# A change to a kernel

A Trainium2 kernel in Tile for eight cores. Each change is traced through the code before it is run; then its result is given, and at the end why.

## The inputs

From the reference program:

~~~python
D_MODEL = 2048
BATCH = 1
SEQ = 256
DEPTH = 2
N_A_LAYERS = DEPTH // 2
N_B_LAYERS = DEPTH - N_A_LAYERS
CONV_WIDTH = 31
HEAD_DIM = 128
N_HEADS = D_MODEL // HEAD_DIM
N_KV_HEADS = 4
GROUP = N_HEADS // N_KV_HEADS
WINDOWS = (128, 512, 2048)
DILATIONS = (1, 4, 16)
BLOCK = 128
PAD_UNIT = math.lcm(*DILATIONS) * BLOCK
ROPE_THETA = 500000.0
ROT_DIM = HEAD_DIM // 4
D_FF = 4 * D_MODEL
NORM_EPS = 1e-6
LN_EPS = 1e-5
kernel_name = "yoco_conformer_dilated_hybrid"
_drawn_inputs = setup_float32
def setup_float32(seed: int = 0) -> dict:
    key = jax.random.key(0)
    ks = jax.random.split(key, 20)
    D = D_MODEL
    f32 = jnp.float32
    def nrm(k, shape, scale):
        return jax.random.normal(k, shape, f32) * scale
    return {
        "x": nrm(ks[0], (BATCH, SEQ, D), 1.0),
        "norm_mix": 1.0 + nrm(ks[1], (DEPTH, D), 0.01),
        "norm_mlp": 1.0 + nrm(ks[2], (DEPTH, D), 0.01),
        "conv_w_in": nrm(ks[3], (N_A_LAYERS, D, 2 * D), D ** -0.5),
        "conv_b_in": nrm(ks[4], (N_A_LAYERS, 2 * D), 0.02),
        "conv_w_dw": nrm(ks[5], (N_A_LAYERS, CONV_WIDTH, D), CONV_WIDTH ** -0.5),
        "conv_b_dw": nrm(ks[6], (N_A_LAYERS, D), 0.02),
        "conv_ln_g": 1.0 + nrm(ks[7], (N_A_LAYERS, D), 0.01),
        "conv_ln_b": nrm(ks[8], (N_A_LAYERS, D), 0.02),
        "conv_w_out": nrm(ks[9], (N_A_LAYERS, D, D), D ** -0.5),
        "conv_b_out": nrm(ks[10], (N_A_LAYERS, D), 0.02),
        "kv_norm": 1.0 + nrm(ks[11], (D,), 0.01),
        "w_kv": nrm(ks[12], (D, 2 * N_KV_HEADS * HEAD_DIM), D ** -0.5),
        "attn_w_q": nrm(ks[13], (N_B_LAYERS, D, N_HEADS * HEAD_DIM), D ** -0.5),
        "attn_w_o": nrm(ks[14], (N_B_LAYERS, N_HEADS * HEAD_DIM, D), (N_HEADS * HEAD_DIM) ** -0.5),
        "mlp_w_in": nrm(ks[15], (DEPTH, D, D_FF), D ** -0.5),
        "mlp_w_out": nrm(ks[16], (DEPTH, D_FF, D), D_FF ** -0.5),
        "final_norm": 1.0 + nrm(ks[17], (D,), 0.01),
    }
def setup_float32(seed=0):
    import zlib
    import numpy as np
    out = dict(_drawn_inputs(seed))
    spreads = {}
    factors = {'norm_mix': 8.0,
     'norm_mlp': 5.094,
     'conv_b_in': 4.06,
     'conv_ln_g': 7.894,
     'conv_ln_b': 4.591,
     'conv_b_out': 2.69,
     'kv_norm': 34.566,
     'final_norm': 32.13,
     'conv_b_dw': 4.216}
    for name, (base, spread) in spreads.items():
        noise = np.random.default_rng([zlib.crc32(name.encode()), seed]).standard_normal(out[name].shape)
        drawn = base * np.exp(spread * noise) if base else spread * noise
        out[name] = __import__('jax').numpy.asarray(drawn.astype(out[name].dtype))
    for name, factor in factors.items():
        out[name] = (out[name] * factor).astype(out[name].dtype)
    return out
def setup_inputs():
    return {k: jnp.asarray(v).astype(jnp.bfloat16) for k, v in setup_float32(0).items()}
~~~

## The kernel

This version passes the check below.

~~~python
import math
import numpy as np
import concourse.bass as bass
from concourse import mybir
BF = mybir.dt.bfloat16
F16 = mybir.dt.float16
F32 = mybir.dt.float32
I32 = mybir.dt.int32
ACT = mybir.ActivationFunctionType
OP = mybir.AluOpType
AX = mybir.AxisListType
ALL = ("core_a", "core_b", "hbm")
EPS = 1e-6
LN_EPS = 1e-5
SYNC = mybir.DependencyInfo(mybir.DependencyClass.Sync, mybir.DependencyReason.DATA)
def input_shard_spec():
    return {
        "conv_w_dw": (None, None, ALL),
        "conv_b_dw": (None, ALL),
        "conv_ln_g": (None, ALL),
        "conv_ln_b": (None, ALL),
        "conv_w_out": (None, None, ALL),
        "conv_b_out": (None, ALL),
        "norm_mlp": (None, ALL),
        "final_norm": (ALL,),
        "attn_w_q": (None, None, ALL),
        "attn_w_o": (None, None, ALL),
        "mlp_w_in": (None, None, ALL),
        "mlp_w_out": (None, ALL, None),
    }
def _bf16(a):
    import ml_dtypes
    return a.astype(ml_dtypes.bfloat16)
def _mask_table():
    q = np.arange(256)
    d = q[:, None] - q[None, :]
    cnt = ((d >= 0) & (d <= 128)).astype(np.float64)
    cnt += ((d >= 0) & (d % 4 == 0)) + 0.0
    cnt += ((d >= 0) & (d % 16 == 0)) + 0.0
    add = np.where(cnt > 0, np.log(np.maximum(cnt, 1)) * math.sqrt(128.0), -1e30).astype(np.float32)
    t = np.zeros((128, 384), np.float32)
    t[:, 0:128] = add[0:128, 0:128]
    t[:, 128:384] = add[128:256, :]
    hi = _bf16(t)
    lo = _bf16(np.where(t < -1e29, 0.0, t - hi.astype(np.float32)))
    return np.concatenate([hi, lo], axis=1)
def _rope_table():
    t = np.zeros((128, 128), np.float32)
    inv = 500000.0 ** (-np.arange(0, 32, 2, dtype=np.float32) / 32)
    ang = np.arange(256, dtype=np.float32)[:, None] * inv[None, :].astype(np.float32)
    c, s = np.cos(ang), np.sin(ang)
    for h in range(2):
        ch, sh = c[128 * h: 128 * h + 128], s[128 * h: 128 * h + 128]
        t[:, 64 * h: 64 * h + 64] = np.concatenate([ch, ch, -sh, sh], axis=1)
    return t
def kernel(tc, ins, outs):
    nc = tc.nc
    G = [list(range(8))]
    out = outs[0]
    PE = mybir.EngineType.PE
    pid = nc.partition_id()
    from contextlib import ExitStack
    with ExitStack() as st:
        cp = st.enter_context(tc.sbuf_pool(name="const", bufs=1))
        wp = st.enter_context(tc.sbuf_pool(name="wts", bufs=1))
        mp = st.enter_context(tc.sbuf_pool(name="mlpw", bufs=3))
        rp = st.enter_context(tc.sbuf_pool(name="recv", bufs=1))
        kp = st.enter_context(tc.sbuf_pool(name="work", bufs=2))
        pm = st.enter_context(tc.psum_pool(name="pm", bufs=5))
        pt = st.enter_context(tc.psum_pool(name="pt", bufs=3))
        st.enter_context(tc.manual_schedule())
        window = []
        def load(dst, src_):
            i = nc.sync.dma_start(out=dst, in_=src_)
            window.append(i)
            depth = 4 if len(window) <= 12 else 6
            if len(window) > depth:
                tc.add_manual_dep(i.ins, window[-1 - depth].ins.name, SYNC, reason="pace the weight loads")
        def rows(v, n):
            return v.rearrange("(t p) -> t p", p=128)
        early = mp.tile([128, 16384], BF, name="mw", tag="mw")
        xs = [early[:, 2048 * h: 2048 * h + 2048] for h in range(2)]
        xT = early[:, 4096:8192].bitcast(F16).rearrange("p (k t) -> p k t", k=16)
        def load_x(h):
            for c in range(2):
                if (h, c) == (0, 1):
                    nc.gpsimd.dma_start(out=xs[0][:, 1024:2048], in_=ins["x"][0, 0:128, 1024:2048])
                    continue
                load(xs[h][:, 1024 * c: 1024 * c + 1024], ins["x"][0, 128 * h: 128 * h + 128, 1024 * c: 1024 * c + 1024])
        load_x(0)
        wci = wp.tile([128, 16, 2, 256], BF, name="wci", tag="wci")
        src = ins["conv_w_in"][0, :, :].rearrange("(k p) (two r c) -> p k two r c", p=128, two=2, r=8)
        for q in range(4):
            for two in (1, 0):
                load(wci[:, 4 * q: 4 * q + 4, two, :], src[:, 4 * q: 4 * q + 4, two, bass.ds(pid, 1), :])
        load_x(1)
        xown = cp.tile([128, 2, 256], BF, name="xown")
        load(xown[:], ins["x"][0, :, :].rearrange("(h p) c -> p h c", p=128)[:, :, bass.ds(pid * 256, 256)])
        def load_cols(w, ap):
            for k in range(0, 16, 2):
                load(w[:, k: k + 2, :], ap[128 * k: 128 * k + 256, :].rearrange("(k p) c -> p k c", p=128))
        def load_in(l):
            w = mp.tile([128, 16, 1024], BF, name="mw", tag="mw")
            for c in range(4):
                for k in range(0, 16, 2):
                    load(w[:, k: k + 2, 256 * c: 256 * c + 256],
                         ins["mlp_w_in"][l, 128 * k: 128 * k + 256, 256 * c: 256 * c + 256].rearrange("(k p) c -> p k c", p=128))
            return w
        def load_out(l):
            w = mp.tile([128, 8, 2048], BF, name="mw", tag="mw")
            for k in range(8):
                for c in range(4):
                    load(w[:, k, 512 * c: 512 * c + 512], ins["mlp_w_out"][l, 128 * k: 128 * k + 128, 512 * c: 512 * c + 512])
            return w
        wco = wp.tile([128, 16, 256], BF, name="wco", tag="wco")
        load_cols(wco, ins["conv_w_out"][0, :, :])
        win0 = load_in(0)
        wout0 = load_out(0)
        cmask = nc.inline_tensor(_mask_table(), name="cmask")
        msk = cp.tile([128, 768], BF, name="msk")
        load(msk[:], cmask[:, :])
        crope = nc.inline_tensor(_rope_table(), name="crope")
        rope = cp.tile([128, 128], F32, name="rope")
        load(rope[:], crope[:, :])
        blank = early[:, 12288:12800]
        nc.vector.memset(blank, 0.0)
        warm_bank = pt.tile([128, 512], F32, name="warm", tag="ptr")
        def warm(n, cols=512):
            for _ in range(n):
                nc.tensor.matmul(warm_bank[:, 0:cols], lhsT=blank[:, 0:128], rhs=blank[:, 0:cols], start=True, stop=True)
        warm(8)
        cid = nc.inline_tensor(_bf16(np.eye(128, dtype=np.float32)), name="cid")
        idb = cp.tile([128, 128], BF, name="idb")
        nc.scalar.dma_start(out=idb[:], in_=cid[:, :])
        nc.scalar.preload_act_table(ACT.Sigmoid)
        colsA = cp.tile([16, 128], BF, name="colsA")
        nc.scalar.dma_start(out=colsA[:], in_=rows(ins["norm_mix"][0, :], 16))
        dwr = cp.tile([32, 256], BF, name="dwr")
        nc.vector.memset(dwr[:], 0.0)
        nc.scalar.dma_start(out=dwr[0:31, :], in_=ins["conv_w_dw"][0, :, :])
        colsB = cp.tile([16, 128], BF, name="colsB")
        nc.vector.memset(colsB[:], 0.0)
        nc.gpsimd.dma_start(out=colsB[4:6, :], in_=rows(ins["conv_ln_g"][0, :], 2))
        nc.gpsimd.dma_start(out=colsB[6:8, :], in_=rows(ins["conv_ln_b"][0, :], 2))
        nc.gpsimd.dma_start(out=colsB[8:10, :], in_=rows(ins["norm_mlp"][0, :], 2))
        nc.gpsimd.dma_start(out=colsB[10:12, :], in_=rows(ins["norm_mlp"][1, :], 2))
        nc.gpsimd.dma_start(
            out=colsB[0:4, :],
            in_=ins["conv_b_in"][0, :].rearrange("(two r t p) -> r two t p", two=2, r=8, p=128)[bass.ds(pid, 1), :, :, :])
        brow = cp.tile([1, 2, 256], BF, name="brow")
        nc.gpsimd.dma_start(out=brow[0:1, 0, :], in_=ins["conv_b_dw"][0:1, :])
        nc.gpsimd.dma_start(out=brow[0:1, 1, :], in_=ins["conv_b_out"][0:1, :])
        idh = cp.tile([128, 128], F16, name="idh")
        nc.vector.tensor_copy(out=idh[:], in_=idb[:])
        idf = cp.tile([128, 128], F32, name="idf")
        nc.vector.tensor_copy(out=idf[:], in_=idb[:])
        eps = cp.tile([128, 1], F32, name="eps")
        nc.vector.memset(eps[:], EPS)
        ones = cp.tile([1, 128], BF, name="ones")
        nc.vector.memset(ones[:], 1.0)
        u = cp.tile([128, 2, 288], F16, name="u")
        nc.vector.memset(u[:, :, 0:32], 0.0)
        recv_tiles = []
        def recv(shape, name, dt=F16):
            t = rp.tile(shape, dt, name=name)
            recv_tiles.append(t)
            return t
        yr = [[[recv([128, 8, 128], f"yr{b}{h}{t}") for t in range(2)] for h in range(2)] for b in range(2)]
        art = [[recv([128, 2, 8, 64], f"ar{h}{t}") for t in range(2)] for h in range(2)]
        ar = [[art[h][c // 2][:, c % 2, :, :] for c in range(4)] for h in range(2)]
        orr = [[art[h][t][:].rearrange("p c r f -> p (c r f)").rearrange("p (r a) -> p r a", r=8) for t in range(2)] for h in range(2)]
        sr = [[recv([128, 8, 4 if i == 0 else 3 if (h, i) == (1, 4) else 2], f"sr{h}_{i}", F32) for i in range(5)] for h in range(2)]
        res = [cp.tile([128, 256], F32, name=f"res{h}") for h in range(2)]
        NS = 60
        cc = st.enter_context(tc.collective(replica_groups=G, shared_outs=[t[:] for t in recv_tiles], sems=NS))
        nsem = [0]
        def allgather(dst, src_):
            s = cc.sems[nsem[0]]
            nsem[0] += 1
            inc = cc.remote_dma_broadcast_einops(dst, src_, remote_sem=s, repeat="R p a -> S p R a")
            cc.wait_inc(s, inc, acquire=[dst])
        def allgather2(dst, src_, dst2, src2):
            s = cc.sems[nsem[0]]
            nsem[0] += 1
            inc = cc.remote_dma_broadcast_einops(dst, src_, remote_sem=s, repeat="R p a -> S p R a")
            inc += cc.remote_dma_broadcast_einops(dst2, src2, remote_sem=s, repeat="R p a -> S p R a")
            cc.wait_inc(s, inc, acquire=[dst, dst2])
        def alltoall(dst, src_):
            s = cc.sems[nsem[0]]
            nsem[0] += 1
            inc = cc.remote_dma_broadcast_einops(dst, src_, remote_sem=s, rearrange="R p S f -> S p R f")
            cc.wait_inc(s, inc, acquire=[dst])
        def mm(o, l, r, a, b):
            nc.tensor.matmul(o, lhsT=l, rhs=r, start=a, stop=b)
        def inv_sqrt(w, between=None):
            y = kp.tile([128, 1], F32, name="nwt")
            t = kp.tile([128, 1], F32, name="nwt2")
            nc.vector.tensor_scalar(out=y[:].bitcast(I32), in0=w[:].bitcast(I32), scalar1=-0.5,
                                    scalar2=float(0x5F3759DF - 2 ** 30), op0=OP.mult, op1=OP.add)
            between and between()
            for c in (3.0, 12.0):
                nc.vector.scalar_tensor_tensor(out=t[:], in0=w[:], scalar=y[:], in1=y[:], op0=OP.mult, op1=OP.mult)
                between and between()
                nc.vector.scalar_tensor_tensor(out=y[:], in0=t[:], scalar=c, in1=y[:], op0=OP.add, op1=OP.mult)
                between and between()
            return y
        def rms16(sum_ap, between=None):
            w = kp.tile([128, 1], F32, name="rstd")
            nc.vector.tensor_scalar(out=w[:], in0=sum_ap, scalar1=-1.0 / 2048, scalar2=EPS, op0=OP.mult, op1=OP.subtract)
            between and between()
            return inv_sqrt(w, between)
        scale = [None, None]
        def set_scale(h, n16):
            s = cp.tile([128, 2], F32, name=f"scale{h}", tag=f"scale{h}", bufs=3)
            nc.vector.tensor_scalar(out=s[:, 0:1], in0=n16[:], scalar1=0.0625, scalar2=1.0, op0=OP.mult, op1=OP.min)
            nc.vector.reciprocal(out=s[:, 1:2], in_=s[:, 0:1])
            scale[h] = s
        def row_of(col):
            p = pt.tile([128, 128], F32, name="prow", tag="ptr")
            mm(p[:], col.broadcast_to([128, 128]), idf[:], True, True)
            r = kp.tile([128, 128], F32, name="rowb", bufs=3)
            nc.scalar.activation(out=r[:], in_=p[:], func=ACT.Copy)
            return r
        def cols_of(raw, n, name):
            p = pt.tile([128, n], BF, name="pcol", tag="ptr")
            nc.tensor.transpose(p[:], raw[:], idb[0:n, 0:n])
            c = cp.tile([128, n], F32, name=name)
            nc.vector.tensor_copy(out=c[:], in_=p[:])
            return c
        gx = cols_of(colsA, 16, "gx")
        dwc = cp.tile([128, 2, 32], F32, name="dwc")
        diag = wp.tile([128, 2, 31, 128], BF, name="diag", tag="diag")
        def diags(t, taps, eng="v"):
            for tap in taps:
                o, col = diag[:, t, tap, :], dwc[:, t, tap: tap + 1]
                if eng == "a":
                    nc.scalar.activation(out=o, in_=idb[:], func=ACT.Copy, scale=col)
                else:
                    e = nc.vector if eng == "v" else nc.gpsimd
                    e.tensor_scalar(out=o, in0=idb[:], scalar1=col, scalar2=None, op0=OP.mult)
        def transpose_x(h, k):
            p = pt.tile([128, 4, 128], BF, name="ptx", tag="ptr")
            for j in range(4):
                nc.tensor.transpose(p[:, j, :], xs[h][:, 128 * (k + j): 128 * (k + j) + 128], idb[:])
            for j in range(4):
                dst, col = xT[:, k + j, 128 * h: 128 * h + 128], gx[:, k + j: k + j + 1]
                if k % 8:
                    nc.scalar.activation(out=dst, in_=p[:, j, :], func=ACT.Copy, scale=col)
                else:
                    nc.vector.tensor_scalar(out=dst, in0=p[:, j, :], scalar1=col, scalar2=None, op0=OP.mult)
        def x_square(h):
            ssx = kp.tile([128, 2], F32, name="ssx")
            for c in range(2):
                sqx = early[:, 8192 + 2048 * h + 1024 * c: 9216 + 2048 * h + 1024 * c]
                nc.scalar.activation(out=sqx, in_=xs[h][:, 1024 * c: 1024 * c + 1024], func=ACT.Square,
                                     scale=1.0 / math.sqrt(2048.0), accum_out=ssx[:, c: c + 1])
            return ssx
        rx_steps, rxs = {}, {}
        def x_rstd_steps(h, ssx):
            w = kp.tile([128, 1], F32, name="rstd")
            nc.vector.scalar_tensor_tensor(out=w[:], in0=ssx[:, 0:1], scalar=-1.0, in1=ssx[:, 1:2], op0=OP.mult, op1=OP.subtract)
            yield
            nc.vector.tensor_scalar(out=w[:], in0=w[:], scalar1=EPS, scalar2=None, op0=OP.subtract)
            yield
            y = kp.tile([128, 1], F32, name="nwt")
            t = kp.tile([128, 1], F32, name="nwt2")
            nc.vector.tensor_scalar(out=y[:].bitcast(I32), in0=w[:].bitcast(I32), scalar1=-0.5,
                                    scalar2=float(0x5F3759DF - 2 ** 30), op0=OP.mult, op1=OP.add)
            yield
            for c in (3.0, 12.0):
                nc.vector.scalar_tensor_tensor(out=t[:], in0=w[:], scalar=y[:], in1=y[:], op0=OP.mult, op1=OP.mult)
                yield
                nc.vector.scalar_tensor_tensor(out=y[:], in0=t[:], scalar=c, in1=y[:], op0=OP.add, op1=OP.mult)
                yield
            rxs[h] = kp.tile([128, 1], F32, name="ratio")
            nc.vector.tensor_scalar(out=rxs[h][:], in0=y[:], scalar1=0.0625, scalar2=None, op0=OP.mult)
            yield
            set_scale(h, y)
            yield
        KORD = list(range(0, 16, 2)) + list(range(1, 16, 2))
        SC = 1.0 / math.sqrt(128.0)
        kT = cp.tile([128, 256], F16, name="kT")
        vv = cp.tile([128, 2, 128], F16, name="vv")
        def ktile(buf, k):
            return buf[k % 2][:, k // 2, :]
        def glu(h, t, pa, pg, row):
            g = kp.tile([128, 128], F32, name="gl", tag="gl", bufs=6)
            nc.vector.tensor_tensor(out=g[:], in0=pg, in1=row[:], op=OP.mult)
            nc.scalar.activation(out=g[:], in_=g[:], func=ACT.Sigmoid, bias=cb[:, 2 + t: 3 + t])
            a = kp.tile([128, 128], F32, name="al", tag="gl", bufs=6)
            nc.vector.tensor_tensor(out=a[:], in0=pa, in1=row[:], op=OP.mult)
            return lambda: nc.vector.scalar_tensor_tensor(out=u[:, t, 32 + 128 * h: 160 + 128 * h], in0=a[:], scalar=cb[:, t: t + 1],
                                                          in1=g[:], op0=OP.add, op1=OP.mult)
        def norm_scale(h, t):
            y = kp.tile([128, 128], F16, name="y16", bufs=3)
            nc.vector.tensor_scalar(out=y[:], in0=res[h][:, 128 * t: 128 * t + 128], scalar1=scale[h][:, 0:1], scalar2=None, op0=OP.mult)
            return y
        def norm_pay(y, t, gain):
            q = pt.tile([128, 128], F16, name="ptr", tag="ptr")
            nc.tensor.transpose(q[:], y[:], idh[:])
            pay = kp.tile([128, 128], F16, name="pay", tag="pay", bufs=4)
            if gain is None:
                nc.vector.tensor_copy(out=pay[:], in_=q[:])
            else:
                nc.vector.tensor_scalar(out=pay[:], in0=q[:], scalar1=gain[:, t: t + 1], scalar2=None, op0=OP.mult)
            return pay
        def square_sum(h, t, ss):
            sq = kp.tile([128, 128], F32, name="sq", tag="gl", bufs=6)
            nc.scalar.activation(out=sq[:], in_=res[h][:, 128 * t: 128 * t + 128], func=ACT.Square, accum_out=ss[:, t: t + 1])
        def norm_ratio(h, i):
            tot = kp.tile([128, 1], F32, name="tot")
            nc.vector.tensor_reduce(out=tot[:], in_=sr[h][i][:, :, 0:2], axis=AX.XY, op=OP.add)
            n16 = rms16(tot[:])
            rc = kp.tile([128, 1], F32, name="ratio")
            nc.vector.tensor_scalar(out=rc[:], in0=n16[:], scalar1=scale[h][:, 1:2], scalar2=0.0625, op0=OP.mult, op1=OP.mult)
            set_scale(h, n16)
            return rc
        def bank():
            return pm.tile([128, 512], F32, name="pmm", tag="pmm")
        def conv(h, between=None):
            if h == 0:
                ssx = x_square(0)
                for k in range(0, 16, 4):
                    transpose_x(0, k)
                yield
                for _ in x_rstd_steps(0, ssx):
                    between()
                rx = rxs[0]
                yield
                pu = [bank() for _ in range(4)]
                for q in range(3):
                    for m in (2, 3, 0, 1):
                        for k in range(4 * q, 4 * q + 4):
                            mm(pu[m][:, 0:128], wci[:, k, m // 2, 128 * (m % 2): 128 * (m % 2) + 128], xT[:, k, 0:128], k == 0, False)
                yield
                for t in range(2):
                    for m in (2 + t, t):
                        for k in range(12, 16):
                            mm(pu[m][:, 0:128], wci[:, k, m // 2, 128 * t: 128 * t + 128], xT[:, k, 0:128], False, k == 15)
                    if t == 0:
                        row = row_of(rx[:])
                    glu(0, t, pu[t][:, 0:128], pu[2 + t][:, 0:128], row)()
            else:
                ssx = x_square(1)
                yield
                rx_steps[1] = x_rstd_steps(1, ssx)
                transpose_x(1, 0)
                transpose_x(1, 4)
                transpose_x(1, 8)
                transpose_x(1, 12)
                yield
                ps = []
                for t in range(2):
                    p = bank()
                    for two in (1, 0):
                        for k in range(16):
                            mm(p[:, 128 * two: 128 * two + 128], wci[:, k, two, 128 * t: 128 * t + 128], xT[:, k, 128:256], k == 0, k == 15)
                        if two == 0 or t:
                            yield
                    ps.append(p)
                for _ in rx_steps[1]:
                    pass
                row = row_of(rxs[1][:])
                fins = [glu(1, t, ps[t][:, 0:128], ps[t][:, 128:256], row) for t in range(2)]
                for fin in fins:
                    fin()
            yield
            ps = [bank() for _ in range(2)]
            ss = kp.tile([128, 4], F32, name="ss4")
            for t in range(2):
                o = ps[t][:, 0:128]
                mm(o, ones[:], brow[0:1, 0, 128 * t: 128 * t + 128], True, False)
                for tap in range(31):
                    if tap == 16:
                        yield
                    s0 = 128 * h + tap + 2
                    mm(o, u[:, t, s0: s0 + 128], diag[:, t, tap, :], False, tap == 30)
                yield
                nc.vector.tensor_reduce(out=ss[:, t: t + 1], in_=o, axis=AX.X, op=OP.add)
                sq = kp.tile([128, 128], F32, name="sq", tag="gl", bufs=6)
                nc.scalar.activation(out=sq[:], in_=o, func=ACT.Square, scale=math.sqrt(2048.0), accum_out=ss[:, 2 + t: 3 + t])
                if t:
                    allgather(sr[h][0][:], ss[:])
                    yield
            def other():
                if h == 0:
                    next(rx_steps[1], None)
            tot = kp.tile([128, 2], F32, name="tot2")
            nc.vector.tensor_reduce(out=tot[:], in_=sr[h][0][:].rearrange("p r (j t) -> p j r t", j=2), axis=AX.XY, op=OP.add)
            other()
            w = kp.tile([128, 1], F32, name="rstd")
            nc.vector.scalar_tensor_tensor(out=w[:], in0=tot[:, 0:1], scalar=tot[:, 0:1], in1=tot[:, 1:2], op0=OP.mult, op1=OP.subtract)
            other()
            nc.vector.tensor_scalar(out=w[:], in0=w[:], scalar1=0.0, scalar2=LN_EPS * 2048.0 * 2048.0, op0=OP.min, op1=OP.subtract)
            mu = kp.tile([128, 1], F32, name="mu")
            nc.vector.tensor_scalar(out=mu[:], in0=tot[:, 0:1], scalar1=1.0 / 2048, scalar2=None, op0=OP.mult)
            r = inv_sqrt(w, other)
            nmr = kp.tile([128, 1], F32, name="nmr")
            nc.vector.scalar_tensor_tensor(out=nmr[:], in0=mu[:], scalar=-1.0, in1=r[:], op0=OP.mult, op1=OP.mult)
            zs = [kp.tile([128, 128], F16, name="z", bufs=4) for _ in range(2)]
            nc.vector.tensor_scalar(out=zs[0][:], in0=ps[0][:, 0:128], scalar1=mu[:], scalar2=r[:], op0=OP.subtract, op1=OP.mult)
            nc.scalar.activation(out=zs[1][:], in_=ps[1][:, 0:128], func=ACT.Identity, scale=r[:], bias=nmr[:])
            yield
            vs = []
            for t in range(2):
                q = pt.tile([128, 128], F16, name="ptr", tag="ptr")
                nc.tensor.transpose(q[:], zs[t][:], idh[:])
                v = kp.tile([128, 128], F32, name="al", tag="gl", bufs=6)
                if t:
                    nc.scalar.activation(out=v[:], in_=q[:], func=ACT.Identity, scale=lng[:, 1:2], bias=cb[:, 7:8])
                else:
                    nc.vector.tensor_scalar(out=v[:], in0=q[:], scalar1=lng[:, 0:1], scalar2=cb[:, 6:7], op0=OP.mult, op1=OP.add)
                sv = kp.tile([128, 128], F32, name="gl", tag="gl", bufs=6)
                vs.append((v, sv))
            for v, sv in vs:
                nc.scalar.activation(out=sv[:], in_=v[:], func=ACT.Sigmoid)
            for t in range(2):
                pay = kp.tile([128, 128], F16, name="pay", tag="pay", bufs=4)
                nc.vector.tensor_tensor(out=pay[:], in0=vs[t][0][:], in1=vs[t][1][:], op=OP.mult)
                allgather(yr[0][h][t][:], pay[:])
            yield
            yield from proj_norm(h, 1, yr[0][h], wco, brow[0:1, 1, :], xown[:, h, :], cb[:, 8:10], yr[1][h])
        def proj_norm(h, i, buf, w, bias_row, old, gain, dst):
            p = bank()
            if bias_row is not None:
                mm(p[:, 0:256], ones[:], bias_row, True, False)
            for n, k in enumerate(KORD):
                mm(p[:, 0:256], ktile(buf, k), w[:, k, :], n == 0 and bias_row is None, n == 15)
            ss = kp.tile([128, 2], F32, name="ss2")
            for t in range(2):
                cs = slice(128 * t, 128 * t + 128)
                nc.vector.tensor_tensor(out=res[h][:, cs], in0=p[:, cs], in1=old[:, cs], op=OP.add)
            ys = [norm_scale(h, t) for t in range(2)]
            for t in range(2):
                square_sum(h, t, ss)
            yield
            pays = [norm_pay(ys[t], t, gain) for t in range(2)]
            allgather(dst[0][:], pays[0][:])
            allgather2(dst[1][:], pays[1][:], sr[h][i][:], ss[:])
            yield
        def mlp(h, i, win, wout, buf, last):
            hid = kp.tile([128, 8, 128], F16, name="hid")
            def relu_square(g, p):
                rl = kp.tile([128, 4, 128], F32, name="rl", tag="f2k", bufs=2)
                nc.vector.scalar_tensor_tensor(out=rl[:], in0=p, scalar=0.0, in1=row[:].unsqueeze(1).broadcast_to([128, 4, 128]),
                                               op0=OP.max, op1=OP.mult)
                nc.scalar.activation(out=hid[:, 4 * g: 4 * g + 4, :], in_=rl[:], func=ACT.Square, scale=0.25)
            pbs = []
            for f in range(8):
                if f % 4 == 0:
                    pbs.append(bank()[:].rearrange("p (m t) -> p m t", m=4))
                for n, k in enumerate(KORD):
                    mm(pbs[-1][:, f % 4, :], win[:, k, 128 * f: 128 * f + 128], ktile(buf, k), n == 0, n == 15)
                if f == 3:
                    rc = norm_ratio(h, i)
                if f == 5:
                    row = row_of(rc[:])
                    relu_square(0, pbs[0])
                if f == 7:
                    relu_square(1, pbs[1])
                yield
            part = kp.tile([128, 4, 8, 64], F16, name="part", tag="part")
            ss = kp.tile([128, 3], F32, name="ss3") if last and h else kp.tile([128, 2], F32, name="ss2")
            def wk(k, c, s0, s1):
                return wout[:, k, :].rearrange("p (s c) -> p s c", s=8)[:, s0: s1, 64 * c: 64 * c + 64]
            def reduce(c):
                red = kp.tile([128, 64], F32, name="red")
                nc.vector.tensor_reduce(out=red[:], in_=ar[h][c].rearrange("p r c -> p c r"), axis=AX.X, op=OP.add)
                rs = res[h][:, 64 * c: 64 * c + 64]
                nc.vector.tensor_tensor(out=rs, in0=rs, in1=red[:], op=OP.add)
            def send(t):
                if last:
                    cs = slice(128 * t, 128 * t + 128)
                    f = kp.tile([128, 128], BF, name="fin", bufs=4)
                    nc.vector.tensor_tensor(out=f[:], in0=res[h][:, cs], in1=gfin[:, cs], op=OP.mult)
                    square_sum(h, t, ss)
                    if t:
                        allgather(sr[h][4][:], ss[:])
                    allgather(yr[0][h][t][:].bitcast(BF), f[:])
                else:
                    pay = norm_pay(norm_scale(h, t), t, None)
                    square_sum(h, t, ss)
                    if t:
                        allgather2(yr[0][h][1][:], pay[:], sr[h][2][:], ss[:])
                    else:
                        allgather(yr[0][h][0][:], pay[:])
            early_k = 2 if h == 0 and not last else 0
            outb = [None] * 5
            def out_mm(c, ks):
                for k in ks:
                    if k == 0:
                        outb[c] = bank()[:, 0: 512 if c < 3 else 256].rearrange("p (s c) -> p s c", c=64)
                    w = wk(k, c, 0, 8) if c < 3 else wk(k, 3, 4 * (c - 3), 4 * (c - 3) + 4)
                    mm(outb[c], hid[:, k, :], w, k == 0, k == 7)
            for c in range(early_k):
                out_mm(c, range(4))
                yield
            for c in range(3):
                if c >= early_k:
                    out_mm(c, range(4))
                    yield
                out_mm(c, range(4, 8))
                p = outb[c]
                nc.scalar.activation(out=part[:, c, :, :], in_=p, func=ACT.Copy, scale=16.0)
                alltoall(ar[h][c], part[:, c, :, :])
                if c:
                    reduce(c - 1)
                yield
            for half in range(2):
                out_mm(3 + half, range(8))
                p = outb[3 + half]
                dst = part[:, 3, 4 * half: 4 * half + 4, :]
                if half:
                    nc.scalar.activation(out=dst, in_=p, func=ACT.Copy, scale=16.0)
                    alltoall(ar[h][3], part[:, 3, :, :])
                    send(0)
                    reduce(2)
                    yield
                else:
                    nc.vector.tensor_scalar(out=dst, in0=p, scalar1=16.0, scalar2=None, op0=OP.mult)
                    yield
            if last and h:
                cs = slice(128, 192)
                f = kp.tile([128, 128], BF, name="fin", bufs=4)
                nc.vector.tensor_tensor(out=f[:, 0:64], in0=res[h][:, cs], in1=gfin[:, cs], op=OP.mult)
                sq = kp.tile([128, 128], F32, name="sq", tag="gl", bufs=6)
                nc.scalar.activation(out=sq[:, 0:64], in_=res[h][:, cs], func=ACT.Square, accum_out=ss[:, 1:2])
                allgather(yr[0][h][1][:, :, 0:64].bitcast(BF), f[:, 0:64])
                cs = slice(192, 256)
                banks = [bank() for _ in range(2)]
                for b in banks:
                    mm(b[:, 0:64], idf[:], res[h][:, cs], True, False)
                for b in banks:
                    for r in range(8):
                        mm(b[:, 0:64], idh[:], ar[h][3][:, r, :], False, r == 7)
                nc.scalar.activation(out=sq[:, 64:128], in_=banks[0][:, 0:64], func=ACT.Square, accum_out=ss[:, 2:3])
                nc.vector.tensor_tensor(out=f[:, 64:128], in0=banks[1][:, 0:64], in1=gfin[:, cs], op=OP.mult)
                allgather(sr[h][4][:], ss[:])
                allgather(yr[0][h][1][:, :, 64:128].bitcast(BF), f[:, 64:128])
            else:
                reduce(3)
                send(1)
            yield
        def attn(h):
            rc = norm_ratio(h, 2)
            cs = kp.tile([128, 64], F32, name="cs")
            nc.vector.tensor_scalar(out=cs[:], in0=rope[:, 64 * h: 64 * h + 64], scalar1=rc[:], scalar2=None, op0=OP.mult)
            p = bank()
            for n, k in enumerate(KORD):
                mm(p[:], ktile(yr[0][h], k), wqkv[:, k, :], n == 0, n == 15)
                if n == 7:
                    yield
            nk = 128 * (h + 1)
            m0 = 0 if h == 0 else 128
            psb = bank()
            ps = psb[:].rearrange("p (j k) -> p j k", j=2)
            for part_ in range(2):
                mm(ps[:, :, 0:nk], idb[:], msk[:, 384 * part_ + m0: 384 * part_ + m0 + nk].unsqueeze(1).broadcast_to([128, 2, nk]),
                   part_ == 0, False)
            qf = kp.tile([128, 512], F32, name="qf", tag="f2k", bufs=2)
            nc.scalar.activation(out=qf[:], in_=p[:], func=ACT.Copy)
            pv = qf[:, 0:384].rearrange("p (n d) -> p n d", n=3)
            qk = kp.tile([128, 3, 128], F16, name="qk")
            def table(a, b):
                return cs[:, a: b].unsqueeze(1).broadcast_to([128, 3, b - a])
            ta = kp.tile([128, 3, 32], F32, name="ta")
            tb = kp.tile([128, 3, 32], F32, name="tb")
            nc.scalar.activation(out=qk[:, :, 32:128], in_=pv[:, :, 32:128], func=ACT.Copy, scale=rc[:])
            nc.vector.tensor_tensor(out=ta[:], in0=pv[:, :, 0:32], in1=table(0, 32), op=OP.mult)
            nc.vector.tensor_tensor(out=tb[:, :, 0:16], in0=pv[:, :, 16:32], in1=table(32, 48), op=OP.mult)
            nc.vector.tensor_tensor(out=tb[:, :, 16:32], in0=pv[:, :, 0:16], in1=table(48, 64), op=OP.mult)
            nc.vector.tensor_tensor(out=qk[:, :, 0:32], in0=ta[:], in1=tb[:], op=OP.add)
            nc.scalar.activation(out=vv[:, h, :], in_=qf[:, 384:512], func=ACT.Copy, scale=rc[:])
            yield
            pk = pt.tile([128, 128], F16, name="pk", tag="ptr")
            nc.tensor.transpose(pk[:], qk[:, 2, :], idh[:])
            pq = pt.tile([128, 2, 128], F16, name="pq", tag="ptr")
            for j in range(2):
                nc.tensor.transpose(pq[:, j, :], qk[:, j, :], idh[:])
            qT = kp.tile([128, 2, 128], F16, name="qT")
            nc.scalar.activation(out=kT[:, 128 * h: 128 * h + 128], in_=pk[:], func=ACT.Copy)
            nc.vector.tensor_copy(out=qT[:], in_=pq[:])
            yield
            for j in range(2):
                mm(ps[:, j, 0:nk], qT[:, j, :], kT[:, 0:nk], False, j == 1)
            nm = kp.tile([128, 2], F32, name="nm")
            nc.vector.tensor_reduce(out=nm[:], in_=ps[:, :, 0:nk], axis=AX.X, op=OP.max)
            nc.vector.tensor_scalar(out=nm[:], in0=nm[:], scalar1=-SC, scalar2=None, op0=OP.mult)
            pe = kp.tile([128, 2, 256], F16, name="pe")
            ls = [kp.tile([128, 1], F32, name=f"ls{j}") for j in range(2)]
            pn = kp.tile([128, 2, 256], F16, name="pn", bufs=1)
            for j in range(2):
                nc.scalar.activation(out=pe[:, j, 0:nk], in_=ps[:, j, 0:nk], func=ACT.Exp, scale=SC, bias=nm[:, j: j + 1],
                                     accum_out=ls[j][:])
                nc.vector.reciprocal(out=ls[j][:], in_=ls[j][:])
                nc.vector.tensor_scalar(out=pn[:, j, 0:nk], in0=pe[:, j, 0:nk], scalar1=ls[j][:], scalar2=None, op0=OP.mult)
            yield
            pT = [kp.tile([128, 2, 128], F16, name=f"pT{j}") for j in range(2)]
            for j in range(2):
                pp = pt.tile([128, 2, 128], F16, name="pp", tag="ptr")
                for b in range(h + 1):
                    nc.tensor.transpose(pp[:, b, :], pn[:, j, 128 * b: 128 * b + 128], idh[:])
                if j:
                    nc.scalar.activation(out=pT[j][:, 0: h + 1, :], in_=pp[:, 0: h + 1, :], func=ACT.Copy)
                else:
                    nc.vector.tensor_copy(out=pT[j][:, 0: h + 1, :], in_=pp[:, 0: h + 1, :])
            yield
            for j in range(2):
                o = pt.tile([128, 128], F32, name="po", tag="ptr")
                for b in range(h + 1):
                    mm(o[:], vv[:, b, :], pT[j][:, b, :], b == 0, b == h)
                pay = kp.tile([128, 128], F16, name="pay", tag="pay", bufs=4)
                if j:
                    nc.scalar.activation(out=pay[:], in_=o[:], func=ACT.Copy)
                else:
                    nc.vector.tensor_copy(out=pay[:], in_=o[:])
                allgather(orr[h][j], pay[:])
            yield
            yield from proj_norm(h, 3, orr[h], wo, None, res[h], cb[:, 10:12], yr[1][h])
        def finish(h):
            tot = kp.tile([128, 1], F32, name="tot")
            nc.vector.tensor_reduce(out=tot[:], in_=sr[h][4][:], axis=AX.XY, op=OP.add)
            rc = kp.tile([128, 1], F32, name="ratio")
            nc.scalar.activation(out=rc[:], in_=tot[:], func=ACT.Sqrt, scale=1.0 / 2048, bias=eps[:])
            nc.vector.reciprocal(out=rc[:], in_=rc[:])
            ob = kp.tile([128, 8, 2, 128], BF, name="ob", tag="part")
            for i, (t, r0, r1) in enumerate(((0, 5, 8), (0, 0, 2), (1, 0, 2), (0, 2, 5), (1, 2, 5), (1, 5, 8))):
                rs = slice(r0, r1)
                dst, src_ = ob[:, rs, t, :], yr[0][h][t][:, rs, :].bitcast(BF)
                if i == 0:
                    nc.scalar.activation(out=dst, in_=src_, func=ACT.Copy, scale=rc[:])
                else:
                    nc.vector.tensor_scalar(out=dst, in0=src_, scalar1=rc[:], scalar2=None, op0=OP.mult)
            for r0, r1, eng in ((0, 2, nc.sync), (2, 5, nc.sync), (5, 8, nc.scalar)):
                eng.dma_start(out=out[0, 128 * h: 128 * h + 128, 256 * r0: 256 * r1],
                              in_=ob[:, r0: r1, :, :].rearrange("p r t c -> p (r t c)"))
        def run(gens, order):
            for ch in order:
                next(gens[int(ch)], None)
        taps0 = iter(range(31))
        conv_gen = [conv(0, lambda: diags(0, [next(taps0)])), conv(1)]
        run(conv_gen, "0")
        pdw = pt.tile([128, 2, 32], BF, name="pdw", tag="ptr")
        for t in range(2):
            nc.tensor.transpose(pdw[:, t, :], dwr[:, 128 * t: 128 * t + 128], idb[0:32, 0:32])
        nc.vector.tensor_copy(out=dwc[:], in_=pdw[:])
        diags(0, [next(taps0) for _ in range(12)])
        diags(1, range(13, 31), "p")
        run(conv_gen, "0")
        diags(0, [next(taps0) for _ in range(5)])
        diags(0, taps0, "a")
        run(conv_gen, "0")
        cb = cols_of(colsB, 16, "cb")
        lng = cp.tile([128, 2], F32, name="lng")
        nc.vector.tensor_scalar(out=lng[:], in0=cb[:, 4:6], scalar1=128.0, scalar2=None, op0=OP.mult)
        run(conv_gen, "0")
        diags(1, range(0, 3), "a")
        diags(1, range(3, 13))
        run(conv_gen, "100000")
        run(conv_gen, "11001")
        colsC = cp.tile([32, 128], BF, name="colsC")
        nc.gpsimd.dma_start(out=colsC[0:16, :], in_=rows(ins["norm_mix"][1, :], 16))
        nc.gpsimd.dma_start(out=colsC[16:32, :], in_=rows(ins["kv_norm"][:], 16))
        run(conv_gen, "1101011")
        wraw = wp.tile([128, 16, 512], BF, name="wraw", tag="diag")
        run(conv_gen, "111")
        for k in range(0, 16, 4):
            for two in range(2):
                for j in (k, k + 2):
                    load(wraw[:, j: j + 2, 256 + 128 * two: 384 + 128 * two],
                         ins["w_kv"][128 * j: 128 * j + 256, 512 * two: 512 * two + 512].rearrange("(k p) c -> p k c", p=128)[
                             :, :, bass.ds((pid // 2) * 128, 128)])
            for j in (k, k + 2):
                load(wraw[:, j: j + 2, 0:256], ins["attn_w_q"][0, 128 * j: 128 * j + 256, :].rearrange("(k p) c -> p k c", p=128))
        mlp_gen = [mlp(h, 1, win0, wout0, yr[1][h], False) for h in range(2)]
        run(mlp_gen, "00000")
        run(conv_gen, "1")
        run(mlp_gen, "00000")
        run(conv_gen, "1")
        run(mlp_gen, "0")
        run(conv_gen, "1")
        nc.scalar.preload_act_table(ACT.Exp)
        wo = wp.tile([128, 16, 256], BF, name="wo", tag="wco")
        load_cols(wo, ins["attn_w_o"][0, :, :])
        win1 = load_in(1)
        wout1 = load_out(1)
        gfin = cp.tile([128, 256], BF, name="gfin")
        load(gfin[:], ins["final_norm"][:].rearrange("(o c) -> o c", o=1).broadcast_to([128, 256]))
        cq = cols_of(colsC, 32, "cq")
        wqkv = wp.tile([128, 16, 512], F16, name="wqkv", tag="wci")
        def scale_qkv(ks):
            for k in ks:
                nc.vector.tensor_scalar(out=wqkv[:, k, 0:256], in0=wraw[:, k, 0:256], scalar1=cq[:, k: k + 1], scalar2=None, op0=OP.mult)
                kv = (wqkv[:, k, 256:512], wraw[:, k, 256:512], cq[:, 16 + k: 17 + k])
                if k % 4 == 3:
                    nc.vector.tensor_scalar(out=kv[0], in0=kv[1], scalar1=kv[2], scalar2=None, op0=OP.mult)
                else:
                    nc.scalar.activation(out=kv[0], in_=kv[1], func=ACT.Copy, scale=kv[2])
        run(mlp_gen, "00000")
        run(mlp_gen, "11")
        run(mlp_gen, "0")
        scale_qkv(range(0, 8))
        run(mlp_gen, "11")
        scale_qkv(range(8, 12))
        run(mlp_gen, "11")
        scale_qkv(range(12, 16))
        attn_gen = [attn(0), attn(1)]
        def through_attention(a, mlp_, h):
            for n_attn, n_mlp in ((2, 1), (1, 1), (1, 2), (1, 1), (1, 2), (1, 1), (1, 2)):
                for _ in range(n_attn):
                    next(a[h], None)
                for _ in range(n_mlp):
                    next(mlp_[1 - h], None)
        through_attention(attn_gen, mlp_gen, 0)
        first = mlp_gen
        mlp_gen = [mlp(h, 3, win1, wout1, yr[1][h], True) for h in range(2)]
        run(mlp_gen, "000")
        run(first, "1")
        run(mlp_gen, "000")
        through_attention(attn_gen, mlp_gen, 1)
        run(mlp_gen, "111")
        nc.scalar.preload_act_table(ACT.Sqrt)
        run(mlp_gen, "0")
        run(mlp_gen, "11")
        finish(0)
        run(mlp_gen, "111")
        run(mlp_gen, "11111111")
        run(mlp_gen, "11")
        finish(1)
~~~

## The check

Each version is built for the chip and then run in the instruction-level simulator with its race detector on. The run must end, and the outputs must be finite and agree with the reference within bounds. A version can fail by a data race, a semaphore race, a deadlock, NaN or inf, wrong values, a read of memory that it has not written, or a refusal by the build. The simulator fills memory that was never written with NaN and refuses most reads of bytes that still belong to an earlier tile. Tile gives a tile its slot at its first write; tiles of one tag take their slots in the order in which the code first writes them, while other ready work may be reordered; a deadlock over slots is found when the kernel is built.

## Change 1, to the kernel above

~~~diff
--- before.py
+++ after.py
@@ -513,6 +513,8 @@
                 if half:
                     nc.scalar.activation(out=dst, in_=p, func=ACT.Copy, scale=16.0)
                     alltoall(ar[h][3], part[:, 3, :, :])
+                    if not last:
+                        yield
                     send(0)
                     reduce(2)
                     yield
@@ -644,10 +646,9 @@
         for t in range(2):
             nc.tensor.transpose(pdw[:, t, :], dwr[:, 128 * t: 128 * t + 128], idb[0:32, 0:32])
         nc.vector.tensor_copy(out=dwc[:], in_=pdw[:])
-        diags(0, [next(taps0) for _ in range(12)])
         diags(1, range(13, 31), "p")
         run(conv_gen, "0")
-        diags(0, [next(taps0) for _ in range(5)])
+        diags(0, [next(taps0) for _ in range(9)])
         diags(0, taps0, "a")
         run(conv_gen, "0")
         cb = cols_of(colsB, 16, "cb")
@@ -697,10 +698,10 @@
                 else:
                     nc.scalar.activation(out=kv[0], in_=kv[1], func=ACT.Copy, scale=kv[2])
         run(mlp_gen, "00000")
-        run(mlp_gen, "11")
-        run(mlp_gen, "0")
+        run(mlp_gen, "10")
+        run(mlp_gen, "110")
         scale_qkv(range(0, 8))
-        run(mlp_gen, "11")
+        run(mlp_gen, "1")
         scale_qkv(range(8, 12))
         run(mlp_gen, "11")
         scale_qkv(range(12, 16))
@@ -714,6 +715,7 @@
         through_attention(attn_gen, mlp_gen, 0)
         first = mlp_gen
         mlp_gen = [mlp(h, 3, win1, wout1, yr[1][h], True) for h in range(2)]
+        run(first, "1")
         run(mlp_gen, "000")
         run(first, "1")
         run(mlp_gen, "000")
~~~

### Trace

1. The diff by hunk.
- Hunk 1: a `yield` in `mlp` after `alltoall(ar[h][3], part[:, 3, :, :])`, only for `not last`. It splits one step in two; near it are tags `y16`, `pay`, `ptr`, `ss2`, `red`.
- Hunk 2: one DVE `diags(0, ...)` call of 12 taps goes, and a later batch grows from 5 to 9. Touches `diag[:, 0, tap, :]` and iterator `taps0`.
- Hunk 3: the "1"/"0" order around `scale_qkv` changes.
- Hunk 4: one added `run(first, "1")`.

2. Is every step of `mlp(0, 1)` still run? With `early_k = 2` the yields are 8 (f), 2 (early), 1 (c=0), 1 (c=1), 2 (c=2), 1 (half 0), then 16 (alltoall), 17 (`send(0)`, `reduce(2)`), 18 (`reduce(3)`, `send(1)`). The old total was 17. Calls: "00000", "00000", "0", "00000" give 16; "10" gives 17; "110" gives 18. All steps run before `attn_gen` starts, so `norm_ratio(0, 2)` finds `sr[0][2]` gathered.

3. `mlp(1, 1)` has `early_k = 0`: 8 + 6 + 1 + 3 = 18. Calls: 1 in "10", 2 in "110", 1, 2, for 6. `through_attention(..., 0)` adds 1+1+2+1+2+1+2 = 10, for 16. The added `run(first, "1")` is 17 and the existing one 18. `attn(1)` begins afterwards, so `yr[0][1]` and `sr[1][2]` are sent. The last-layer generators skip the new yield, so their strings keep their counts.

4. Can the new yield hold a PSUM bank across other work? `outb[4]` is last read by the `nc.scalar.activation(out=dst, in_=p, ...)` before the yield. The other outputs were copied earlier. `mlp(1)` f=0 takes one `pmm` bank of five while none of `mlp(0)`'s stays unread. At h=1 the interposed work is after step 17: the new `mlp_gen` "000" opens one bank. No slot cycle arises.

5. Does another generator change what `send(0)` reads? It uses `scale[h]`, `res[h]` and `ss`. For h=0, `mlp(1)` f=0..2 runs between; `norm_ratio` is at f==3, and would set `scale[1]` only. For h=1, step 17 comes after `attn(0)`, which sets `scale[0]`. `res` is per h. `reduce(0)` and `reduce(1)` precede at steps 12 and 14 in both halves, so columns 0:128 are complete.

6. Tag `ss2` has two buffers and late first writes. `attn(0)`'s `proj_norm` writes its `ss` in `attn` call 7 and sends it in call 8; `mlp(1)` first writes its own at step 17, later. `mlp(0, 3)` writes its own much later. First-write order gives no tile held behind a later one. `pay` and `y16` live inside a step.

7. Could a peer overwrite `art` before a late `reduce`? `orr[h]` aliases it. A peer's attention payload needs this core's `send(1)`, whose values depend on `reduce(2)` and `reduce(3)`; `send(0)` depends on `reduce(0)` and `reduce(1)`. That causal chain survives the split. Each gather still takes its own `cc.sems[nsem[0]]`, and the number of calls is unchanged against `NS = 60`, so no semaphore is shared anew.

8. Taps: `x_rstd_steps` yields 1+1+1+4+1+1 = 9 times, so `between` draws taps 0..8. The new batch draws 9..17; the "a" remainder is 18..30, 13 taps. Before: 12 + 9 + 5, leaving 5. All 31 are built once.

9. Who writes `dwc` before tap 0? The copy from `pdw` precedes the second `run(conv_gen, "0")`, where `between` fires. `diag[:, 0]` is first read in `conv(0)`'s fifth call, within "100000"; the ACT taps are written before the third. The ACT form, `Copy` with a `[128, 1]` fp32 scale, is legal: the Trainium skill's ScalarE page gives scale as a per-partition pointer operand. Those 13 wait on the load of `idb` and on DVE's `dwc`, which waits on PE transposes already issued: no cycle.

10. `scale_qkv` covers 0..7, 8..11, 12..15, all before `attn(0)`'s `wqkv[:, k, :]`. `cq` and `wraw` are defined above the moved lines.

11. Weighing: the riskiest change is `send(1)` of each half moving a step later. The counts of 18 close it, since both finish before their attention half reads. Nothing found fails; a pass is forecast.

Verdict before the run: it passes the check (chance of passing: 94 in 100).

### Result

The version passed the check.

## Why change 1 passed

A near version read memory that it had not written, or went out of bounds:

~~~text
concourse.bass_interp.WorkerFailure: Worker process crashed during simulation: 1 (exit code 1), 2 (exit code 1), 3 (exit code 1), 4 (exit code 1), 5 (exit code 1), 6 (exit code 1), 7 (exit code 1), 8 (exit code 1)
Worker 1 raised RuntimeError: Attempt to read data for sbuf tensor sr1_2_276 (id: 43) accessed memory that's uninitialized
(The other workers' errors are in this exception's `raised`, and on stderr.)
~~~

From that version to this one:

~~~diff
--- before.py
+++ after.py
@@ -716,4 +716,5 @@
         first = mlp_gen
         mlp_gen = [mlp(h, 3, win1, wout1, yr[1][h], True) for h in range(2)]
+        run(first, "1")
         run(mlp_gen, "000")
         run(first, "1")
~~~

The weak point is generator `mlp(1, 1)`. The new `yield` gives it 18 steps: 8 for `f`, 6 in the `c` loop, 1 for the first half, 2 in the second, 1 for `reduce(3)` and `send(1)`.

The calls before and during `through_attention(attn_gen, mlp_gen, 0)` make 6 + 10 = 16. The added `run(first, "1")` and the existing one make 17 and 18. So `allgather2(yr[0][h][1][:], pay[:], sr[h][2][:], ss[:])` is traced before `through_attention(attn_gen, mlp_gen, 1)`, where `norm_ratio(h, 2)` reads `sr[1][2]`.

The near version lacks the added line and stops at 17. Nothing advances `first` afterwards, so its `send(1)` is never traced and nothing fills `sr[1][2]`. The message names `sr1_2_276`, which is `f"sr{h}_{i}"` with h = 1, i = 2. It does not name the reader, but the only printed read of that tile is the `tensor_reduce` in `norm_ratio`, called from `attn(1)`.

The rule is from the code: `next(gens[int(ch)], None)` advances one `yield`, so where a generator has no call to spare an extra `yield` needs an extra call. `mlp(0, 1)` also gets 18 calls, and the last-layer generators skip the new `yield`.

On a chip. No chip run of this version is shown, and a pass in the simulator leaves that open.

The trace in hindsight. Step 3 decided it: it counted 16, then "is 17 and the existing one 18", and placed both before `attn(1)`. The near run confirms that count, since it fails with exactly one call fewer. One sentence of step 6 is false as written: `y16` does not always live inside a step, because `proj_norm` writes `ys` before its first `yield` and reads them in `norm_pay` after it; inside `send` of `mlp`, which the new `yield` moves, it does. Step 5 is loose: only `f` = 0 of `mlp(1, 1)` runs before `send(0)` of `mlp(0, 1)`, and `f` = 1 and 2 run between that and `send(1)`. Neither changes the verdict. Recounted, `mlp(0, 1)` has 16 + 1 + 1 calls, and the taps split 9, 9 and 13, which is 31. The pass settles the slot doubts of steps 4 and 6, which the build decides, and, for the simulator, the `art` overwrite doubt of step 7.

To carry over. When a `yield` is added to a generator that is stepped by hand-written call strings, recount its steps and calls for each instance, and check that the last step's send is traced before the code that reads the gathered buffer.
